# A change to a kernel

A Trainium2 kernel in raw Bass. Each change is traced through the code before it is run; then its result is given, and at the end why.

## The inputs

From the reference program:

~~~python
D_MODEL = 2048
BATCH = 1
SEQ = 512
DEPTH = 1
MEM_LEN = 256
HEAD_DIM = 128
N_CONV_GROUPS = 4
CONV_W = N_CONV_GROUPS * HEAD_DIM
CONV_K = 31
N_FOX_HEADS = 8
FOX_W = N_FOX_HEADS * HEAD_DIM
N_MEM_HEADS = 4
MEM_W = N_MEM_HEADS * HEAD_DIM
MIX_W = CONV_W + FOX_W + MEM_W
Q_BLOCK = 128
EPS = 1e-6
FORGET_BIAS_INIT = 2.0
SPLITS = (
    CONV_W,
    2 * CONV_W,
    3 * CONV_W,
    3 * CONV_W + FOX_W,
    3 * CONV_W + 2 * FOX_W,
    3 * CONV_W + 3 * FOX_W,
    3 * CONV_W + 3 * FOX_W + N_FOX_HEADS,
    3 * CONV_W + 4 * FOX_W + N_FOX_HEADS,
    3 * CONV_W + 4 * FOX_W + N_FOX_HEADS + MEM_W,
)
D_IN = 3 * CONV_W + 4 * FOX_W + N_FOX_HEADS + 2 * MEM_W
CHUNK = 64
MIX_WIDTH = D_MODEL
ATT_WIDTH = MIX_WIDTH // 2
HG_WIDTH = MIX_WIDTH - ATT_WIDTH
ATT_HEAD_DIM = 128
ATT_HEADS = ATT_WIDTH // ATT_HEAD_DIM
ATT_LEFT_CHUNKS = 8
ATT_BAND = ATT_LEFT_CHUNKS + 1
MAX_REL = 128
HG_EXPAND = 128
HG_HEADS = HG_WIDTH // HG_EXPAND
HG_KDIM = HG_EXPAND
def setup_inputs(seed=0):
    out = dict(first_inputs(seed))
    for name, value in second_inputs(seed + 1).items():
        if name != "x":
            out[name + "_2"] = value
    return out
def setup_inputs(seed=0):
    import zlib
    import numpy as np
    out = dict(_drawn_inputs(seed))
    spreads = {}
    factors = {'norm_g': 2.717,
     'mem_norm_g': 8.0,
     'b_f': 52.144,
     'conv_b': 7.751,
     'conv_ln_g': 5.496,
     'conv_ln_b': 8.0,
     'b_ada_2': 5.746,
     'q_norm_g_2': 8.0,
     'k_norm_g_2': 8.0,
     'rel_bias_2': 2.972,
     'lower_bounds_2': 2.842}
    for name, (base, spread) in spreads.items():
        noise = np.random.default_rng([zlib.crc32(name.encode()), seed]).standard_normal(out[name].shape)
        drawn = base * np.exp(spread * noise) if base else spread * noise
        out[name] = __import__('jax').numpy.asarray(drawn.astype(out[name].dtype))
    for name, factor in factors.items():
        out[name] = (out[name] * factor).astype(out[name].dtype)
    return out
~~~

## The kernel

This version passes the check below. Parts that the changes do not touch are left out, as marked.

~~~python
from contextlib import ExitStack
import concourse.bass as bass
from concourse import mybir
ALU = mybir.AluOpType
ACT = mybir.ActivationFunctionType
AX_X = mybir.AxisListType.X
F32 = mybir.dt.float32
F32R = mybir.dt.float32r
BF16 = mybir.dt.bfloat16
U16 = mybir.dt.uint16
P = 128
D = 2048
KT = D // P
S = 512
# ... lines 15 to 27 left out
NATT = 8
# ... lines 29 to 57 left out
TILE0 = {}
_t = 0
for _name, (_n, _w) in PHASES.items():
    TILE0[_name] = _t
# ... lines 62 to 75 left out
        self.sem, self.base, self.per = sem, {}, {}
# ... lines 77 to 84 left out
        self.eng, self.sem, self.n = eng, sem, 0
    def step(self, ins):
        self.n += 1
        ins.then_inc(self.sem, 1)
    def settle(self):
        if self.n:
            self.eng.wait_ge(self.sem, self.n)
# ... lines 92 to 97 left out
def build(nc, wt, ada, bias, xT, memT, pw, cols_d, consts_d, starts_d, masks_d, spill, c_row, cum_rows, out):
    ctx = ExitStack()
    with ctx:
        def sb(name, shape, dt=F32, stack=ctx):
            return stack.enter_context(nc.sbuf_tensor(name, shape, dt))
        def sem(name):
            return ctx.enter_context(nc.semaphore(name))
        act_hi = sb("act_hi", [P, KT, S], F32R)
        act_lo = sb("act_lo", [P, KT, S], F32R)
# ... lines 107 to 109 left out
        Y = sb("Y", [P, KT, S])
        raw = sb("raw", [P, 2, D])
        w_hi = sb("w_hi", [P, 2, D], F32R)
        w_lo = sb("w_lo", [P, 2, D], F32R)
# ... lines 114 to 117 left out
        mod = sb("mod", [P, 48])
# ... lines 119 to 121 left out
        gall = sb("gall", [P, KT])
# ... lines 123 to 126 left out
        ssq_a = sb("ssq_a", [P, S])
        ssq_b = sb("ssq_b", [P, S])
        r1 = sb("r1", [P, S])
        wk = sb("wk", [P, 4, S])
        ones_r = sb("ones_r", [P, P], F32R)
        ones, ident = consts[:, 0:P], consts[:, P:2 * P]
# ... lines 133 to 139 stand in the diff
        with ExitStack() as early:
            mem_raw = sb("mem_raw", [P, KT, MEM], F32, early)
# ... lines 142 to 149 left out
        c_all = sb("c_all", [P, D], F32, first)
        cT = ssq_a
# ... lines 152 to 179 left out
        ps_s = ctx.enter_context(nc.psum_tensor("ps_s", [P, 2, S], F32))
# ... lines 181 to 193 left out
        s_raw = [sem("s_raw0"), sem("s_raw1")]
# ... lines 195 to 199 left out
        w_hi_done = sem("w_hi_done")
        w_split = sem("w_split")
        proj_done = sem("proj_done")
        evac = [sem("evac0"), sem("evac1")]
        mem_split = sem("mem_split")
        moving = sem("moving")
        moving_hi = sem("moving_hi")
# ... lines 207 to 250 left out
        squares_ready = Count(sem("squares_ready"), out1=4)
        squares_added = Count(sem("squares_added"), out1=2)
        residual_tile = Count(sem("residual_tile"), out1=2)
# ... lines 254 to 268 left out
        scores_masked = Count(sem("scores_masked"), hg=1)
        kv_full = Count(sem("kv_full"), hg=2)
# ... lines 271 to 280 stand in the diff
                probsT_ready, value_ready, heads_full, heads_done, gate_in, gate_soft, gate_log, gate_sig,
                side_full, side_free, side_in, ln_ready, ln_soft, ln_log, ln_sig, pw_in, pw_full,
# ... lines 283 to 294 left out
        def tile_no(phase, i, j):
            return PHASES[phase][1] * i + (TILE0[phase] + j)
        def half(phase, i, j):
            return PHASES[phase][1] // 2 * i + (TILE0[phase] + j) // 2
        def slot(phase, j):
            return (TILE0[phase] + j) % 2
        def loop(eng, phase, body, peel=0, head=0, order=None):
            n = PHASES[phase][0]
            def once(i):
                if order is not None:
                    order.again()
                body(i)
                if order is not None:
                    order.settle()
            if order is not None:
                order.settle()
            for i in range(head):
                once(i)
            if n - peel - head > 1:
                with eng.Fori(head, n - peel) as i:
                    once(i)
            else:
                peel = n - head
            for i in range(n - peel, n):
                once(i)
        block = ctx.enter_context(nc.Block())
        @block.sync
        def _(sp):
            sp.dma_start(cols[:, :], cols_d).then_inc(s_cols, 16)
            for k in range(4):
                c = slice(k * S, (k + 1) * S)
                sp.dma_start(raw[:, 0, c], wt[0][:, c]).then_inc(s_first[k], 16)
                sp.dma_start(Y[:, k, :], xT[:, k, :]).then_inc(s_early[k], 16)
            sp.dma_start(raw[:, 1, :], wt[1]).then_inc(s_raw[1], 16)
            sp.dma_start(Y[:, 4:8, :], xT[:, 4:8, :]).then_inc(s_x[1], 16)
            sp.wait_ge(s_credits, 1)
            def load(phase, i, j, ahead=3):
# ... lines 332 to 334 left out
                sp.wait_ge(w_split, t + ahead)
                s = (TILE0[phase] + j + ahead) % 2
                sp.dma_start(raw[:, s, :], wt[t + ahead]).then_inc(s_raw[s], 16)
            load("quad", 0, 0, 2)
            for g in (2, 3):
                sp.dma_start(Y[:, 4 * g:4 * g + 4, :], xT[:, 4 * g:4 * g + 4, :]).then_inc(s_x[g], 16)
# ... lines 341 to 353 left out
            def ada_piece(g, slot):
# ... lines 355 to 358 left out
                sp.dma_start(ada_ring[:, slot, :], ada[g]).then_inc(s_ada[slot], 16)
# ... lines 360 to 376 left out
            def out1(i):
                for j in range(2):
                    load("out1", i, j)
                    ada_ahead("out1", i, j)
                    sp.wait_ge(residual_tile.sem, residual_tile.at("out1", i, j + 1))
                    sp.dma_start(spill[2 * i + j], Y[:, 2 * i + j, :]).then_inc(s_store[j], 16)
# ... lines 383 to 385 left out
            def att(i):
                sp.wait_ge(bias_used.sem, bias_used.at("att", i, 0))
                sp.dma_start(bt[:, :], bias[i]).then_inc(s_bias, 16)
# ... lines 389 to 393 left out
            loop(sp, "hg", lambda i: [load("hg", i, j) for j in range(4)])
# ... lines 395 to 399 left out
            def out2(i):
                for j in range(2):
# ... lines 402 to 404 left out
                    if not (isinstance(i, int) and i == 7):
                        sp.dma_start(stage2[:, j, :], spill[2 * i + (2 + j)]).then_inc(s_stage[j], 16)
            loop(sp, "out2", out2, peel=2)
            for j in range(2):
                sp.wait_ge(s_store[j], 16 * 16)
# ... lines 410 to 426 stand in the diff
                    mm(o, wh, lo[:, k, 0:n], start=False, stop=False)
                    last = mm(o, wl, hi[:, k, 0:n], start=False, stop=at == KT - 1)
                    if at == KT - 1:
                        last.then_inc(proj_done, 1)
                    elif used is not None:
                        last.then_inc(used, 1)
                    if hooks and at in hooks:
                        hooks[at]()
# ... lines 435 to 456 left out
            def quad():
                banks = (ps_s[:, 0, :], ps_s[:, 1, :], ps_t[:, 0, :], ps_t[:, 1, :])
                for k in range(KT):
# ... lines 460 to 462 left out
                    elif n == 0:
                        pe.wait_ge(w_split, TILE0["quad"] + g + 2)
                    pe.wait_ge(moving, 1 + k + 1)
                    if k == KT - 1:
                        side("xnorm", 0, 0, x_sum)
                    for m in range(4):
# ... lines 469 to 473 left out
                        if n == 3 and m == 3:
                            last.then_inc(proj_done, 1)
# ... lines 476 to 490 left out
            def scores(phase, i, t, q, k):
                pe.wait_ge(qk_ready.sem, qk_ready.at(phase, i, 1))
                pe.wait_ge(scores_free.sem, scores_free.at(phase, i, max(t - 1, 0)))
                w = P * (t + 1)
                mm(ps_s[:, t % 2, 0:w], q[:, t * P:(t + 1) * P], k[:, 0:w], start=True, stop=True,
                   skip_group_check=True).then_inc(scores_full.sem, 1)
# ... lines 497 to 562 left out
            def channel_sum(k):
                def body():
                    pe.wait_ge(side_in.sem, side_in.at("gate", 0, k + 1))
                    for c in range(NCONV):
                        last = mm(ps_x[:, :], ones, (Y[:, c, :], qkv[:, c, :])[k], start=c == 0, stop=c == NCONV - 1)
                    return last
                return lambda: side("gate", 0, k, body)
            project("gate", 0, 0, hooks={3: channel_sum(0)})
            project("gate", 0, 1, hooks={3: channel_sum(1)})
            project("gate", 0, 2)
            project("gate", 0, 3, used=x_used)
# ... lines 574 to 579 left out
                        last = mm(bank, pwt[:, c, m * P:(m + 1) * P], qkv[:, c, :], start=c == 0, stop=c == NCONV - 1)
                    last.then_inc(pw_full.sem, 1)
            late = [*range(4, KT), *range(4)]
# ... lines 583 to 590 stand in the diff
                mm(ps_x[:, :], ones, ssq_a[:, :], start=True, stop=False)
                pe.wait_ge(squares_ready.sem, squares_ready.at("out1", 7, 3))
                mm(ps_o[:, :], ones, wk[:, 3, :], start=False, stop=True).then_inc(norm2_sum, 1)
# ... lines 594 to 602 stand in the diff
                steps += [(j, k) for j in range(2) for k in range(LEAD, KT)]
# ... lines 604 to 610 stand in the diff
                    last = mm(ps_p[:, s, :], wl, act_hi[:, k, :], start=False, stop=k == KT - 1)
                    if k == KT - 1:
                        last.then_inc(proj_done, 1)
            def att(i):
                q, k, v = qkv2[:, 0, :], qkv2[:, 1, :], qkv2[:, 2, :]
                def square_sum(j):
# ... lines 617 to 623 stand in the diff
                    sums, scored = {4: lambda: square_sum(1)}, (10, 11, 14)
# ... lines 625 to 631 stand in the diff
                                            13: lambda: turn_probs("att", i, 1, tp2[:, 0, :]),
                                            14: lambda: turn_probs("att", i, 2, tp2[:, 0, :]),
                                            15: lambda: turn_probs("att", i, 3, tp2[:, 0, :])})
                weigh("att", i, 3, qkv2[:, 3, :], tp2[:, 1, :])
            loop(pe, "att", att, head=1)
            def hg(i):
                def level(n):
                    def body():
# ... lines 640 to 646 left out
                        for t in range(QT):
                            c = slice(t * P, (t + 1) * P)
                            moving, o = (right[:, c], ps_s[:, 0, c]) if n == 0 else (
# ... lines 650 to 686 left out
                project("hg", i, 3, hooks={0: level(3), 2: level(4), 4: level(5), 6: level(6), 8: level(7),
                                           9: lambda: turn_value("hg", i, 1, hvT[:, :], QT),
                                           11: chunk_states, 13: within, 15: across},
                        used=h_used if isinstance(i, int) and i == 7 else None)
# ... lines 691 to 699 left out
        def _(act):
# ... lines 701 to 703 left out
            def split(phase, i, j, ahead=1):
                t = tile_no(phase, i, j) + ahead
                if isinstance(t, int) and t >= NTILES:
                    return
                s = (TILE0[phase] + j + ahead) % 2
                act.wait_ge(s_raw[s], 16 * (half(phase, i, j + ahead) + 1))
                act.wait_ge(proj_done, t if not isinstance(t, int) else max(t, 1))
                fn(w_hi[:, s, :], raw[:, s, :], ACT.Copy).then_inc(w_hi_done, 1)
# ... lines 712 to 724 left out
            def sigmoid(phase, i, j, k, src, dst):
                if src is None:
                    act.wait_ge(proj_done, tile_no(phase, i, j) + 2)
# ... lines 728 to 735 left out
            def x_hi(g):
                for k in range(4 * g, 4 * g + 4):
                    if g == 0:
                        act.wait_ge(s_first[k], 16)
                        c = slice(k * S, (k + 1) * S)
                        fn(w_hi[:, 0, c], raw[:, 0, c], ACT.Copy).then_inc(first_hi, 1)
# ... lines 742 to 744 left out
                    fn(act_hi[:, k, :], Y[:, k, :], ACT.Identity, scale=col("norm_g", k)).then_inc(moving_hi, 1)
            def x_squares(g):
                for k in range(4 * g, 4 * g + 4):
                    if k >= 2:
                        act.wait_ge(sq_y if k % 2 else sq_x, k // 2)
                    fn(wk[:, k % 2, :], Y[:, k, :], ACT.Square).then_inc(sqs, 1)
            def mem_highs(g):
                act.wait_ge(s_mem[g], 16)
                for k in range(4 * g, 4 * g + 4):
                    fn(mem_hi[:, k, :], mem_raw[:, k, :], ACT.Identity, scale=col("mem_norm_g", k)).then_inc(mem_high, 1)
# ... lines 755 to 768 left out
            rows(r1[:, :], ps_x[:, :], D, wk[:, 3, :]).then_inc(side_free.sem, 1)
# ... lines 770 to 789 left out
            rows(mem_norm, ps_x[:, 0:MEM], D, mem_total).then_inc(side_free.sem, 1)
# ... lines 791 to 799 left out
            def mem(i):
# ... lines 801 to 804 left out
                fn(mkv[:, 1, i, :], ps_x[:, 0:MEM], ACT.Copy).then_inc(side_free.sem, 1)
            loop(act, "mem", mem, head=1)
            act.wait_ge(proj_done, tile_no("mem", 3, 1) + 2)
            act.wait_ge(s_cum_rows, 16)
            act.dma_start(Y[:, 4:4 + NFOX, :], cum_rows.unsqueeze(0).broadcast_to([P, NFOX, S])).then_inc(s_cum_all, 16)
            act.wait_ge(s_c_row, 16)
            act.dma_start(c_all[:, :], c_row.rearrange("p k -> (p k)").unsqueeze(0).broadcast_to([P, D])).then_inc(
# ... lines 812 to 815 left out
            def memh(i):
# ... lines 817 to 819 left out
                fn(qkv[:, 3, 0:MEM], mkv[:, 1, i, :], ACT.Copy).then_inc(value_ready.sem, 1)
                act.wait_ge(max_ready.sem, max_ready.at("memh", i, 1))
                for t in range(QT):
                    e = fn(tp[:, 0, t * MEM:(t + 1) * MEM], ps_s[:, t // 2, t % 2 * MEM:(t % 2 + 1) * MEM], ACT.Exp,
                           bias=stat[:, 1, t:t + 1], accum_out=stat[:, 2, t:t + 1])
# ... lines 825 to 828 left out
                fn(stat[:, 4, 0:1], one_c, ACT.Copy).then_inc(exp_done.sem, 1)
                for j in range(MT):
                    act.wait_ge(probsT_full.sem, probsT_full.at("memh", i, j + 1))
                    fn(tp[:, 1, j * S:(j + 1) * S], ps_t[:, j, :], ACT.Copy).then_inc(probsT_ready.sem, 1)
# ... lines 833 to 839 left out
            fn(cn[:, :, :].rearrange("p t h -> p (t h)"), ps_x[:, 0:QT * NFOX], ACT.Copy).then_inc(side_free.sem, 1)
            def exps(phase, i, t, pr):
                act.wait_ge(max_ready.sem, max_ready.at(phase, i, t + 1))
                e = pr[:, CAUSAL[t]:CAUSAL[t] + P * (t + 1)]
                fn(e, e, ACT.Exp, bias=stat[:, 1, t:t + 1], accum_out=stat[:, 2, t:t + 1]).then_inc(exp_done.sem, 1)
            def probsT(phase, i, j, pt):
# ... lines 846 to 848 left out
                fn(pt[:, CAUSAL_T[j]:CAUSAL_T[j] + n], ps_t[:, j % 2, 0:n], ACT.Identity, scale=scale).then_inc(
                    probsT_ready.sem, 1)
            def value_out(phase, i, j, dst):
                act.wait_ge(proj_done, tile_no(phase, i, j) + 2)
                o.step(fn(dst, ps_p[:, slot(phase, j), :], ACT.Copy))
                o.settle()
                act.sem_inc(evac[slot(phase, j)], 1)
                act.sem_inc(value_ready.sem, 1)
            def value_turned(phase, i, k, dst):
                act.wait_ge(side_full.sem, side_full.at(phase, i, k))
                fn(dst, ps_x[:, :], ACT.Copy).then_inc(side_free.sem, 1)
# ... lines 860 to 888 left out
            def ln_silu(channels):
                for c in (*channels, channels[-1] + 1):
                    if c <= channels[-1]:
                        softplus(qkv[:, c, :], Y[:, c, :]).then_inc(ln_soft.sem, 1)
# ... lines 893 to 902 left out
            def y_hi(order_):
                for k in order_:
                    fn(act_hi[:, k, :], Y[:, k, :], ACT.Copy).then_inc(moving_hi, 1)
            act.wait_ge(heads_done.sem, heads_done.at("fox", 7, 1))
            for k in range(4, KT):
                act.wait_ge(x_used, k + 1) if k < KT - 1 else act.wait_ge(proj_done, tile_no("out1", 0, 0) + 1)
                y_hi([k])
            conv_gate(3)
            split("out1", 0, 0)
# ... lines 912 to 914 left out
            def squares(i, j):
                act.wait_ge(residual_tile.sem, residual_tile.at("out1", i, j + 1))
                act.wait_ge(squares_added.sem, squares_added.at("out1", i, j))
                y, s = Y[:, 2 * i + j, :], j % 2
# ... lines 919 to 921 left out
            def out1(i):
                if not (isinstance(i, int) and i == 0):
                    split("out1", i, 0)
# ... lines 925 to 936 stand in the diff
            o.step(fn(wk[:, 2, :], ps_o[:, :], ACT.Ln, scale=1.0 / D, bias=col("eps_square")))
            o.settle()
            fn(wk[:, 2, :], wk[:, 2, :], ACT.Exp, scale=-0.5).then_inc(norm2_rows.sem, 1)
            for k in range(KT):
                if k == 2:
                    act.wait_ge(side_full.sem, side_full.at("norm2", 0, 1))
                    o.step(fn(r1[:, :], ps_x[:, :], ACT.Ln, scale=1.0 / D, bias=eps_c))
                    o.settle()
# ... lines 945 to 957 stand in the diff
                    if j == 0:
                        act.wait_ge(heads_done.sem, heads_done.at("att", i, 0))
                    src = ps_p[:, slot("att", j), :]
                    if isinstance(i, int) and j == 0:
                        src = qkv2[:, 0, :]
                        o.step(fn(src, ps_p[:, slot("att", j), :], ACT.Copy))
                        o.settle()
                        act.sem_inc(evac[slot("att", j)], 1)
                    o.step(fn(wk[:, 0, :], src, ACT.Square))
                    o.settle()
                    fn(sq2_hi[:, :], wk[:, 0, :], ACT.Copy).then_inc(squares_hi.sem, 1)
                def norm_rows(j):
                    act.wait_ge(side_full.sem, side_full.at("att", i, j + 1))
                    o.step(fn(wk[:, 1, :], ps_x[:, :], ACT.Ln, scale=1.0 / P, bias=eps_c))
                    o.settle()
# ... lines 973 to 979 stand in the diff
                    norm(0)
                    split("att", i, 1)
# ... lines 982 to 986 left out
                    exps("att", i, t, tp2[:, 0, :])
                value_out("att", i, 2, qkv2[:, 2, :])
                split("att", i, 3)
                exps("att", i, 3, tp2[:, 0, :])
# ... lines 991 to 995 left out
            def hg(i):
                split("hg", i, 0)
                act.wait_ge(proj_done, tile_no("hg", i, 0) + 2)
                softplus(wk[:, 1, :], ps_p[:, slot("hg", 0), :]).then_inc(gate_soft.sem, 1)
# ... lines 1000 to 1006 left out
                fn(hd[:, 0, :], wk[:, 0, :], ACT.Ln, scale=hcol[:, 1, bass.ds(i, 1)],
                   bias=hcol[:, 2, bass.ds(i, 1)]).then_inc(forget_log.sem, 1)
# ... lines 1009 to 1022 left out
                fn(hkn[:, :, :].rearrange("p t d -> p (t d)"), ps_x[:, :], ACT.Copy).then_inc(side_free.sem, 1)
# ... lines 1024 to 1029 left out
                if isinstance(i, int):
                    for k in range(KT - 1):
                        act.wait_ge(h_used, k + 1)
                        fn(act_hi[:, k, :], Y[:, k, :], ACT.Copy).then_inc(moving_hi, 1)
# ... lines 1034 to 1036 left out
                fn(sq3_hi[:, :], wk[:, 0, :], ACT.Copy).then_inc(squares_hi.sem, 1)
                if isinstance(i, int):
                    act.wait_ge(proj_done, tile_no("hg", i, 3) + 2)
                    softplus(wk[:, 2, :], ps_p[:, slot("hg", 3), :]).then_inc(gate_soft.sem, 1)
# ... lines 1041 to 1046 left out
                fn(ssq_a[:, :], ssq_a[:, :], ACT.Exp, scale=-0.5).then_inc(rms_rows.sem, 1)
# ... lines 1048 to 1051 left out
            act.wait_ge(proj_done, tile_no("out2", 0, 0) + 1)
            act.wait_ge(heads_done.sem, heads_done.at("hg", 7, 1))
            fn(act_hi[:, KT - 1, :], Y[:, KT - 1, :], ACT.Copy).then_inc(moving_hi, 1)
            def out2(i):
                if not (isinstance(i, int) and i == 0):
                    split("out2", i, 0)
                split("out2", i, 1)
            loop(act, "out2", out2, peel=1, head=1)
        @block.vector
        def _(dve):
            o = Order(dve, own["dve"])
            tt, ts, stt = dve.tensor_tensor, dve.tensor_scalar, dve.scalar_tensor_tensor
# ... lines 1064 to 1066 left out
            def split(phase, i, j, ahead=1):
                t = tile_no(phase, i, j) + ahead
                if isinstance(t, int) and t >= NTILES:
                    return
# ... lines 1071 to 1084 stand in the diff
                dve.wait_ge(gate_sig.sem, gate_sig.at(phase, i, k))
            dve.wait_ge(s_credits, 1)
            dve.wait_ge(s_cols, 16)
            def x_lo(g):
                for k in range(4 * g, 4 * g + 4):
                    if g == 0:
                        dve.wait_ge(first_hi, k + 1)
                        c = slice(k * S, (k + 1) * S)
                        last = tt(w_lo[:, 0, c], raw[:, 0, c], w_hi[:, 0, c].bitcast(F32), ALU.subtract)
                        last.then_inc(first_split, 1)
                    dve.wait_ge(moving_hi, 1 + k + 1)
                    stt(act_lo[:, k, :], Y[:, k, :], col("norm_g", k), act_hi[:, k, :].bitcast(F32), ALU.mult,
                        ALU.subtract).then_inc(moving, 1)
                if g == 0:
                    dve.wait_ge(first_split, 4)
                    dve.sem_inc(w_split, 1)
                    dve.sem_inc(w_hi_done, 1)
# ... lines 1102 to 1114 left out
            def log_sigmoid_z(phase, i, k, z, dst):
                dve.wait_ge(gate_soft.sem, gate_soft.at(phase, i, k))
                stt(dst, z, 0.0, dst, ALU.min, ALU.subtract).then_inc(gate_log.sem, 1)
                dve.wait_ge(gate_sig.sem, gate_sig.at(phase, i, k))
            def mem_lows(g):
                for k in range(4 * g, 4 * g + 4):
                    dve.wait_ge(mem_high, k + 1)
                    dve.wait_ge(mem_sq, k + 1)
                    stt(mem_lo[:, k, :], mem_raw[:, k, :], col("mem_norm_g", k), mem_hi[:, k, :].bitcast(F32), ALU.mult,
                        ALU.subtract).then_inc(mem_split, 1)
# ... lines 1125 to 1142 left out
            tt(hcol[:, 4, :], l1, hcol[:, 0, :], ALU.subtract).then_inc(conv_in, 1)
            banks = (ps_s[:, 0, :], ps_s[:, 1, :], ps_t[:, 0, :], ps_t[:, 1, :])
            dve.wait_ge(side_free.sem, side_free.at("xnorm", 0, 1))
            for n in range(2):
                dve.wait_ge(quad_done, 2 * n + 1)
                gate_z("quad", 0, n + 1, banks[2 * n], wk[:, 1, :])
                dve.wait_ge(proj_done, 5) if n else dve.wait_ge(quad_done, 2)
# ... lines 1150 to 1155 left out
            def conv(i):
# ... lines 1157 to 1159 left out
                dve.wait_ge(proj_done, tile_no("conv", i, 0) + 2)
# ... lines 1161 to 1167 left out
                dve.wait_ge(proj_done, tile_no("conv", i, 1) + 2)
# ... lines 1169 to 1172 left out
            dve.wait_ge(evac[slot("conv", 1)], half("conv", 1, 1) + 2)
# ... lines 1174 to 1185 left out
            dve.wait_ge(proj_done, tile_no("flog", 0, 0) + 2)
# ... lines 1187 to 1197 left out
            dve.tensor_tensor_scan(cT[0:NFOX, :], wk[0:NFOX, 3, :], wk[0:NFOX, 2, :], 0.0, ALU.mult,
                                   ALU.add).then_inc(side_in.sem, 1)
            def mem_value(i):
                s0 = slot("mem", 0)
                dve.wait_ge(proj_done, tile_no("mem", i, 0) + 2)
# ... lines 1203 to 1212 left out
            stt(c_act[:, :], col("c_2", 0, KT), 0.0, c_act[:, :], ALU.min, ALU.subtract).then_inc(gate_log.sem, 1)
# ... lines 1214 to 1293 left out
            def ada_step(phase, i, j):
                per, g0 = ADA_PER[phase], ADA_G0[phase]
                for n in range(sum(ADA_AT[phase][:j]), sum(ADA_AT[phase][:j + 1])):
                    w = ada_ring[:, n % 2, :]
                    dve.wait_ge(s_ada[n % 2], 8 * per * i + 16 * ((g0 + n) // 2 + 1))
                    dve.tensor_tensor_reduce(
                        out=w, in0=w, in1=c_all[:, n % 2 * ADA_PIECE:(n % 2 + 1) * ADA_PIECE], scale=1.0, scalar=0.0,
                        op0=ALU.mult, op1=ALU.add, accum_out=halves[:, n:n + 1]).then_inc(ada_used, 1)
# ... lines 1302 to 1311 left out
            def fox(i):
# ... lines 1313 to 1315 left out
                dve.wait_ge(proj_done, tile_no("fox", i, 0) + 2)
                do(stt(qkv[:, 0, :], ps_p[:, slot("fox", 0), :], SCALE, r1[:, :], ALU.mult, ALU.mult))
                dve.sem_inc(evac[slot("fox", 0)], 1)
# ... lines 1319 to 1322 left out
                dve.wait_ge(proj_done, tile_no("fox", i, 1) + 2)
                do(tt(qkv[:, 1, :], ps_p[:, slot("fox", 1), :], r1[:, :], ALU.mult))
                dve.sem_inc(evac[slot("fox", 1)], 1)
# ... lines 1326 to 1339 left out
                tt(Y[:, 4 + i, :], ps_o[:, :], wk[:, 3, :], ALU.mult).then_inc(heads_done.sem, 1)
# ... lines 1341 to 1344 left out
            def conv_gate(j):
                dve.wait_ge(proj_done, tile_no("gate", 0, j) + 2)
                gate_z("gate", 0, j + 1, ps_p[:, slot("gate", j), :], wk[:, 1, :])
                dve.sem_inc(evac[slot("gate", j)], 1)
# ... lines 1349 to 1369 left out
            def ln_silu(channels):
                for c in (*channels, channels[-1] + 1):
                    if c <= channels[-1]:
                        dve.wait_ge(ln_soft.sem, ln_soft.at("gate", 0, c + 1))
                        stt(qkv[:, c, :], Y[:, c, :], 0.0, qkv[:, c, :], ALU.min, ALU.subtract).then_inc(ln_log.sem, 1)
# ... lines 1375 to 1386 left out
            def y_lo(order_):
                for k in order_:
                    lows[0] += 1
                    dve.wait_ge(moving_hi, 1 + KT + lows[0])
                    tt(act_lo[:, k, :], Y[:, k, :], act_hi[:, k, :].bitcast(F32), ALU.subtract).then_inc(moving, 1)
# ... lines 1392 to 1403 left out
            do(tt(hcol[:, 5, :], hcol[:, 3, :], hcol[:, 4, :], ALU.add))
            do(dve.reciprocal(hcol[:, 5, :], hcol[:, 5, :]))
            do(tt(hcol[:, 0, :], hcol[:, 3, :], hcol[:, 5, :], ALU.mult))
            do(ts(hcol[:, 1, :], hcol[:, 0, :], -1.0, 1.0, ALU.mult, ALU.add))
            do(ts(hcol[:, 2, :], hcol[:, 0, :], LB_LEAST, None, ALU.max))
            do(ts(gall[:, :], mod[:, KT:2 * KT], 1.0, None, ALU.add))
            do(tt(gall[:, :], gall[:, :], col("norm_g_2", 0, KT), ALU.mult))
            tt(c_act[:, :], col("final_g", 0, KT), col("final_g", 0, KT), ALU.mult).then_inc(gain_square, 1)
            do(tt(gall[:, :], gall[:, :], col("final_g", 0, KT), ALU.mult))
            do(ts(hcol[:, 6, 0:1], col("q_norm_g_2"), SCALE, None, ALU.mult))
            def out1(i):
                for j in range(2):
                    s = slot("out1", j)
# ... lines 1417 to 1422 stand in the diff
                    o.settle()
# ... lines 1424 to 1447 stand in the diff
                dve.wait_ge(squares_hi.sem, squares_hi.at(phase, i, j + 1))
                tt(lo, wk[:, 0, :], hi.bitcast(F32), ALU.subtract).then_inc(side_in.sem, 1)
            def att(i):
                def normed(j, gcol):
                    dve.wait_ge(rms_rows.sem, rms_rows.at("att", i, j + 1))
                    s = slot("att", j)
                    if isinstance(i, int) and j == 0:
                        do(stt(qkv2[:, j, :], qkv2[:, j, :], gcol, wk[:, 1, :], ALU.mult, ALU.mult))
                    else:
                        do(stt(qkv2[:, j, :], ps_p[:, s, :], gcol, wk[:, 1, :], ALU.mult, ALU.mult))
# ... lines 1458 to 1460 left out
                def add_bias(t, e):
                    w = P * (t + 1)
                    n = min(w, 2 * P)
                    if w > n:
# ... lines 1465 to 1471 stand in the diff
                    square_lo("att", i, 0, sq2_hi[:, :], sq2_lo[:, :])
                    split("att", i, 1)
# ... lines 1474 to 1484 left out
                dve.wait_ge(max_ready.sem, max_ready.at("att", i, 4))
# ... lines 1486 to 1489 left out
                dve.wait_ge(heads_full.sem, heads_full.at("att", i, 1))
                tt(Y[:, i, :], ps_o[:, :], wk[:, 3, :], ALU.mult).then_inc(heads_done.sem, 1)
            loop(dve, "att", att, head=1, order=o)
            o.settle()
            o.again()
            do(dve.memset(hA[:, :, :], 0.0))
# ... lines 1496 to 1502 stand in the diff
                square_lo("hg", i, 0, sq3_hi[:, :], sq3_lo[:, :])
                y2_lo(range(11, KT - 1))
                s, t = slot("hg", 3), tile_no("out2", 0, 1)
                w = slot("out2", 1)
                dve.wait_ge(gate_soft.sem, gate_soft.at("hg", i, 3))
                stt(wk[:, 2, :], ps_p[:, s, :], 0.0, wk[:, 2, :], ALU.min, ALU.subtract).then_inc(gate_log.sem, 1)
                dve.wait_ge(s_raw[w], 16 * (half("out2", 0, 1) + 1))
                dve.wait_ge(proj_done, t)
                dve.tensor_copy(w_hi[:, w, :], raw[:, w, :]).then_inc(w_hi_done, 1)
                dve.wait_ge(rms_rows.sem, rms_rows.at("hg", i, 1))
                do(stt(wk[:, 0, :], ps_o[:, :], col("hg_norm_g_2"), ssq_a[:, :], ALU.mult, ALU.mult))
# ... lines 1514 to 1516 left out
                tt(Y[:, 8 + i, :], wk[:, 0, :], wk[:, 3, :], ALU.mult).then_inc(heads_done.sem, 1)
                dve.wait_ge(w_hi_done, t + 2)
                tt(w_lo[:, w, :], raw[:, w, :], w_hi[:, w, :].bitcast(F32), ALU.subtract).then_inc(w_split, 1)
            def hg(i):
# ... lines 1521 to 1532 left out
                dve.tensor_tensor_scan(hb[:, :], starts[:, :], hd[:, 0, :], 0.0, ALU.mult, ALU.add).then_inc(decay_ready.sem, 1)
                dve.wait_ge(decay_ready.sem, decay_ready.at("hg", i, 1))
                def diff(n):
# ... lines 1536 to 1540 left out
                    tt(blocks(hd[:, n % 2, :], width), b, r, ALU.subtract).then_inc(level_diff.sem, 1)
# ... lines 1542 to 1589 left out
                tt(Y[:, 8 + i, :], wk[:, 2, :], wk[:, 3, :], ALU.mult).then_inc(heads_done.sem, 1)
# ... lines 1591 to 1595 left out
            def out2(i):
                for j in range(2):
# ... lines 1598 to 1604 left out
                    dve.wait_ge(proj_done, tile_no("out2", i, j) + 2)
# ... lines 1606 to 1612 left out
        def _(pool):
# ... lines 1614 to 1619 left out
            pool.sem_inc(s_raw[0], 16)
# ... lines 1621 to 1630 left out
            for k in range(KT):
# ... lines 1632 to 1639 left out
                else:
# ... lines 1641 to 1643 left out
                    o.step(tt(mem_total, mem_total, mem_norm, ALU.add))
                    o.settle()
                    pool.sem_inc(mem_added, 1)
            def out1(i):
                for j in range(1 if isinstance(i, int) and i == 7 else 2):
                    pool.wait_ge(squares_ready.sem, squares_ready.at("out1", i, 2 * j + 2))
                    o.step(tt(ssq_a[:, :], ssq_a[:, :], wk[:, j, :], ALU.add))
                    o.step(tt(ssq_b[:, :], ssq_b[:, :], wk[:, 2 + j, :], ALU.add))
# ... lines 1652 to 1661 stand in the diff
                    if n == 0:
                        pool.wait_ge(side_full.sem, side_full.at("hg", i, 0))
                        o.step(tt(hkd[:, :], hk[:, :], hd[:, 0, :], ALU.mult))
# ... lines 1665 to 1688 left out
def kernel(**inputs):
# ... lines 1690 to 1751 left out
    bias = np.empty((NATT, P, 2 * P + 1), np.float32)
# ... lines 1753 to 1779 left out
~~~

## The check

Each version is built for the chip and then run in the instruction-level simulator with its race detector on. The run must end, and the outputs must be finite and agree with the reference within bounds. A version can fail by a data race, a semaphore race, a deadlock, NaN or inf, wrong values, a read of memory that it has not written, or a refusal by the build. The simulator fills memory that was never written with NaN and refuses most reads of bytes that still belong to an earlier tile.

## Change 1, to the kernel above

~~~diff
--- before.py
+++ after.py
@@ -133,7 +133,7 @@
         causal_b = masks[:, 0, :]
         def col(name, k=0, n=1):
             return cols[:, COLS[name][0] + k:COLS[name][0] + k + n]
-        h_ring = ((wk[:, 0, :], ssq_a[:, :]), (wk[:, 1, :], wk[:, 3, :]))
+        h_ring = (wk[:, 0, :], wk[:, 1, :], ssq_a[:, :], wk[:, 3, :])
         one_c, eps_c = col("one"), col("eps")
         mkv = sb("mkv", [P, 2, NMEMH, MEM])
         ada_ring = mkv[:, :, :, :].rearrange("p a h m -> p a (h m)")
@@ -271,10 +271,13 @@
         states_ready = Count(sem("states_ready"), hg=1)
         s_out = sem("s_out")
         s_starts = sem("s_starts")
-        h_full = sem("h_full")
         x_used = sem("x_used")
         h_used = sem("h_used")
-        h_odd = sem("h_odd")
+        o_used = sem("o_used")
+        quarter_hi = sem("quarter_hi")
+        quarter_split = sem("quarter_split")
+        half_hi = sem("half_hi")
+        half_split = sem("half_split")
         credited = [w_hi_done, w_split, proj_done, *evac, moving, moving_hi] + [
             c.sem for c in (
                 qk_ready, scores_full, scores_free, max_ready, exp_done, probs_ready, probsT_full,
@@ -410,17 +413,21 @@
         @block.tensor
         def _(pe):
             mm = pe.matmul
-            def project(phase, i, j, hi=act_hi, lo=act_lo, n=S, order=range(KT), hooks=None, use=None, used=None):
+            def project(phase, i, j, hi=act_hi, lo=act_lo, n=S, order=range(KT), hooks=None, use=None, used=None,
+                        halved=False):
                 s = slot(phase, j)
-                pe.wait_ge(w_split, tile_no(phase, i, j) + 2)
+                if halved:
+                    pe.wait_ge(half_split, 1)
+                else:
+                    pe.wait_ge(w_split, tile_no(phase, i, j) + 2)
                 pe.wait_ge(evac[s], half(phase, i, j) + 1)
                 for at, k in enumerate(order):
                     if use == "y":
                         pe.wait_ge(moving, 1 + KT + at + 1)
-                    elif use == "h":
-                        pe.wait_ge(h_odd, at // 2 + 1) if at % 2 else pe.wait_ge(moving, 1 + 2 * KT + at // 2 + 1)
+                    elif halved and at == KT // 2:
+                        pe.wait_ge(w_split, tile_no(phase, i, j) + 2)
                     elif use == "y2":
-                        pe.wait_ge(moving, 1 + 2 * KT + KT // 2 + at + 1)
+                        pe.wait_ge(moving, 1 + 3 * KT + at + 1)
                     wh, wl = w_hi[:, s, k * P:(k + 1) * P], w_lo[:, s, k * P:(k + 1) * P]
                     o = ps_p[:, s, 0:n]
                     mm(o, wh, hi[:, k, 0:n], start=at == 0, stop=False)
@@ -583,8 +590,11 @@
             def out1(i):
                 first = isinstance(i, int) and i == 0
                 project("out1", i, 0, order=late, use="y", hooks={10: pointwise} if first else None)
-                project("out1", i, 1, order=late, use="y")
-            loop(pe, "out1", out1, head=1)
+                if isinstance(i, int) and i == 7:
+                    project("out1", i, 1, used=o_used)
+                else:
+                    project("out1", i, 1, order=late, use="y")
+            loop(pe, "out1", out1, head=1, peel=1)
             def both_sums():
                 pe.wait_ge(squares_added.sem, squares_added.at("out1", 7, 1))
                 mm(ps_o[:, :], ones, ssq_b[:, :], start=True, stop=False)
@@ -594,9 +604,9 @@
                 pe.wait_ge(squares_ready.sem, squares_ready.at("out1", 7, 4))
                 return mm(ps_x[:, :], ones, wk[:, 1, :], start=False, stop=True)
             side("norm2", 0, 0, both_sums)
-            LEAD = 10
+            LEAD = 13
             def first_pair():
-                pe.wait_ge(w_split, tile_no("att", 0, 1) + 2)
+                pe.wait_ge(w_split, tile_no("att", 0, 0) + 2)
                 for j in range(2):
                     pe.wait_ge(evac[slot("att", j)], half("att", 0, j) + 1)
                 steps = [(j, k) for k in range(LEAD) for j in range(2)]
@@ -604,7 +614,11 @@
                 for j, k in steps:
                     s = slot("att", j)
                     if j == 0:
-                        pe.wait_ge(h_odd, k // 2 + 1) if k % 2 else pe.wait_ge(moving, 1 + 2 * KT + k // 2 + 1)
+                        pe.wait_ge(moving, 1 + 2 * KT + k + 1)
+                    elif k == 12:
+                        pe.wait_ge(w_split, tile_no("att", 0, 1) + 2)
+                    elif k % 4 == 0:
+                        pe.wait_ge(quarter_split, k // 4 + 1)
                     wh, wl = w_hi[:, s, k * P:(k + 1) * P], w_lo[:, s, k * P:(k + 1) * P]
                     mm(ps_p[:, s, :], wh, act_hi[:, k, :], start=k == 0, stop=False)
                     mm(ps_p[:, s, :], wh, act_lo[:, k, :], start=False, stop=False)
@@ -617,7 +631,7 @@
                     side("att", i, j, sum_rows(sq2_hi[:, :], sq2_lo[:, :], "att", i, j))
                 if isinstance(i, int):
                     first_pair()
-                    sums, scored = {1: lambda: square_sum(0), 6: lambda: square_sum(1)}, (11, 12, 15)
+                    sums, scored = {3: lambda: square_sum(0), 9: lambda: square_sum(1)}, (13, 14, 15)
                 else:
                     project("att", i, 0)
                     project("att", i, 1, hooks={4: lambda: square_sum(0)})
@@ -625,7 +639,8 @@
                 project("att", i, 2, hooks={**sums,
                                             scored[0]: lambda: scores("att", i, 0, q, k),
                                             scored[1]: lambda: scores("att", i, 1, q, k),
-                                            scored[2]: lambda: scores("att", i, 2, q, k)})
+                                            scored[2]: lambda: scores("att", i, 2, q, k)},
+                        halved=isinstance(i, int))
                 project("att", i, 3, hooks={1: lambda: scores("att", i, 3, q, k),
                                             4: lambda: turn_value("att", i, 2, v, QT),
                                             12: lambda: turn_probs("att", i, 0, tp2[:, 0, :]),
@@ -925,12 +940,20 @@
                     squares(i, -1)
                 split("out1", i, 1)
                 squares(i, 0)
+                if isinstance(i, int) and i == 7:
+                    act.wait_ge(s_raw[1], 16 * (half("att", 0, 1) + 1))
+                    for q in range(3):
+                        act.wait_ge(o_used, 4 * q + 4)
+                        c = slice(q * S, (q + 1) * S)
+                        fn(w_hi[:, 1, c], raw[:, 1, c], ACT.Copy).then_inc(quarter_hi, 1)
             act.wait_ge(gain_square, 1)
             o.step(fn(c_act[:, :], c_act[:, :], ACT.Ln, bias=eps_c))
             o.settle()
             o.step(fn(c_act[:, :], c_act[:, :], ACT.Exp, scale=0.5))
-            loop(act, "out1", out1, head=1, order=o)
+            loop(act, "out1", out1, head=1, peel=1, order=o)
             squares(8, -1)
+            act.wait_ge(proj_done, tile_no("out1", 7, 1) + 2)
+            fn(w_hi[:, 1, 3 * S:4 * S], raw[:, 1, 3 * S:4 * S], ACT.Copy).then_inc(w_hi_done, 1)
             o.settle()
             o.again()
             act.wait_ge(norm2_sum, 1)
@@ -945,13 +968,7 @@
                     act.sem_inc(side_free.sem, 1)
                     o.step(fn(r1[:, :], r1[:, :], ACT.Exp, scale=-0.5))
                 act.wait_ge(norm2_tiles.sem, norm2_tiles.at("norm2", 0, k + 1))
-                h = h_ring[k % 2][k // 2 % 2]
-                if k % 2 == 0:
-                    fn(act_hi[:, k, :], h, ACT.Identity, bias=mod[:, k:k + 1]).then_inc(moving_hi, 1)
-                else:
-                    o.step(fn(h, h, ACT.Identity, bias=mod[:, k:k + 1]))
-                    o.settle()
-                    fn(act_hi[:, k, :], h, ACT.Copy).then_inc(h_full, 1)
+                fn(act_hi[:, k, :], h_ring[k % 4], ACT.Identity, bias=mod[:, k:k + 1]).then_inc(moving_hi, 1)
             def att(i):
                 def norm(j):
                     act.wait_ge(proj_done, tile_no("att", i, j) + 2)
@@ -973,7 +990,10 @@
                     act.sem_inc(side_free.sem, 1)
                     fn(wk[:, 1, :], wk[:, 1, :], ACT.Exp, scale=-0.5).then_inc(rms_rows.sem, 1)
                 if isinstance(i, int):
-                    split("att", i, 1)
+                    act.wait_ge(s_raw[0], 16 * (half("att", 0, 2) + 1))
+                    act.wait_ge(proj_done, tile_no("att", 0, 0) + 2)
+                    fn(w_hi[:, 0, 0:D // 2], raw[:, 0, 0:D // 2], ACT.Copy).then_inc(half_hi, 1)
+                    fn(w_hi[:, 0, D // 2:D], raw[:, 0, D // 2:D], ACT.Copy).then_inc(w_hi_done, 1)
                     norm(0)
                 else:
                     split("att", i, 0)
@@ -1071,14 +1091,9 @@
                 s = (TILE0[phase] + j + ahead) % 2
                 dve.wait_ge(w_hi_done, t + 2)
                 tt(w_lo[:, s, :], raw[:, s, :], w_hi[:, s, :].bitcast(F32), ALU.subtract).then_inc(w_split, 1)
-            def split_whole(phase, i, j, ahead=1):
-                t = tile_no(phase, i, j) + ahead
-                s = (TILE0[phase] + j + ahead) % 2
-                dve.wait_ge(s_raw[s], 16 * (half(phase, i, j + ahead) + 1))
-                dve.wait_ge(proj_done, t)
-                dve.tensor_copy(w_hi[:, s, :], raw[:, s, :]).then_inc(w_hi_done, 1)
-                dve.wait_ge(w_hi_done, t + 2)
-                tt(w_lo[:, s, :], raw[:, s, :], w_hi[:, s, :].bitcast(F32), ALU.subtract).then_inc(w_split, 1)
+            def split_part(s, c, done, n, count):
+                dve.wait_ge(done, n)
+                tt(w_lo[:, s, c], raw[:, s, c], w_hi[:, s, c].bitcast(F32), ALU.subtract).then_inc(count, 1)
             def log_sigmoid(phase, i, j, k, dst):
                 dve.wait_ge(gate_soft.sem, gate_soft.at(phase, i, k))
                 stt(dst, ps_p[:, slot(phase, j), :], 0.0, dst, ALU.min, ALU.subtract).then_inc(gate_log.sem, 1)
@@ -1417,6 +1432,9 @@
                     if not (isinstance(i, int) and i + j == 0):
                         split("out1", i, j)
                     ada_step("out1", i, j)
+                    if isinstance(i, int) and i + j == 8:
+                        for q in range(3):
+                            split_part(1, slice(q * S, (q + 1) * S), quarter_hi, q + 1, quarter_split)
                     dve.wait_ge(proj_done, tile_no("out1", i, j) + 2)
                     dve.wait_ge(s_stage[j], 16 * i + 16)
                     o.step(tt(Y[:, 2 * i + j, :], ps_p[:, s, :], stage1[:, j, :], ALU.add))
@@ -1424,24 +1442,28 @@
                     dve.sem_inc(evac[s], 1)
                     dve.sem_inc(residual_tile.sem, 1)
                 ada_out("out1", i)
-            loop(dve, "out1", out1, head=1, order=o)
+            loop(dve, "out1", out1, head=1, peel=1, order=o)
             o.settle()
             o.again()
-            split_whole("att", 0, 0)
+            split_part(1, slice(3 * S, 4 * S), w_hi_done, tile_no("att", 0, 1) + 2, w_split)
             dve.wait_ge(norm2_rows.sem, norm2_rows.at("norm2", 0, 1))
-            def h_lo(k):
-                dve.wait_ge(moving_hi, 1 + 2 * KT + k // 2 + 1)
-                stt(act_lo[:, k, :], h_ring[0][k // 2 % 2], mod[:, k:k + 1], act_hi[:, k, :].bitcast(F32), ALU.add,
-                    ALU.subtract).then_inc(moving, 1)
-            for k in range(KT):
+            def h_scaled(k):
                 if k == 1:
                     dve.wait_ge(side_full.sem, side_full.at("norm2", 0, 1))
                 if k >= 4:
-                    dve.wait_ge(h_odd, k // 2 - 1) if k % 2 else dve.wait_ge(moving, 1 + 2 * KT + k // 2 - 1)
-                stt(h_ring[k % 2][k // 2 % 2], Y[:, k, :], gall[:, k:k + 1], wk[:, 2, :], ALU.mult, ALU.mult).then_inc(
+                    dve.wait_ge(moving, 1 + 2 * KT + k - 3)
+                stt(h_ring[k % 4], Y[:, k, :], gall[:, k:k + 1], wk[:, 2, :], ALU.mult, ALU.mult).then_inc(
                     norm2_tiles.sem, 1)
-                if k % 2:
-                    h_lo(k - 1)
+            def h_lo(k):
+                dve.wait_ge(moving_hi, 1 + 2 * KT + k + 1)
+                stt(act_lo[:, k, :], h_ring[k % 4], mod[:, k:k + 1], act_hi[:, k, :].bitcast(F32), ALU.add,
+                    ALU.subtract).then_inc(moving, 1)
+            h_scaled(0)
+            h_scaled(1)
+            for k in range(KT):
+                h_lo(k)
+                if k + 2 < KT:
+                    h_scaled(k + 2)
             for j in range(2):
                 dve.wait_ge(s_store[j], 16 * 8)
             def square_lo(phase, i, j, hi, lo):
@@ -1465,7 +1487,8 @@
                         o.step(ts(e[:, 0:w - n], ps_s[:, t % 2, 0:w - n], bt[:, 2 * P:2 * P + 1], None, ALU.add))
                     return tt(e[:, w - n:w], ps_s[:, t % 2, w - n:w], bt[:, 2 * P - n:2 * P], ALU.add)
                 if isinstance(i, int):
-                    split("att", i, 1)
+                    split_part(0, slice(0, D // 2), half_hi, 1, half_split)
+                    split_part(0, slice(D // 2, D), w_hi_done, tile_no("att", 0, 2) + 2, w_split)
                     square_lo("att", i, 0, sq2_hi[:, :], sq2_lo[:, :])
                 else:
                     split("att", i, 0)
@@ -1496,7 +1519,7 @@
             dve.wait_ge(s_starts, 16)
             def y2_lo(tiles):
                 for k in tiles:
-                    dve.wait_ge(moving_hi, 1 + 2 * KT + KT // 2 + k + 1)
+                    dve.wait_ge(moving_hi, 1 + 3 * KT + k + 1)
                     tt(act_lo[:, k, :], Y[:, k, :], act_hi[:, k, :].bitcast(F32), ALU.subtract).then_inc(moving, 1)
             def last_head(i):
                 y2_lo(range(11))
@@ -1652,10 +1675,6 @@
                     o.settle()
                     pool.sem_inc(squares_added.sem, 1)
             loop(pool, "out1", out1, peel=1, order=o)
-            for n in range(KT // 2):
-                pool.wait_ge(h_full, n + 1)
-                tt(act_lo[:, 2 * n + 1, :], h_ring[1][n % 2], act_hi[:, 2 * n + 1, :].bitcast(F32),
-                   ALU.subtract).then_inc(h_odd, 1)
             def hg(i):
                 for n in range(NLEV):
                     pool.wait_ge(level_exps.sem, level_exps.at("hg", i, n + 1))
~~~

### Trace

**1. The diff, hunk by hunk.**
- `h_ring` becomes four flat buffers: wk0, wk1, ssq_a, wk3.
- `h_full` and `h_odd` go. `o_used`, `quarter_hi`, `quarter_split`, `half_hi` and `half_split` come, all uncredited.
- `project` gains `halved`, and "y2" waits at `1 + 3 * KT`.
- PE out1: peeled, and the last tile runs in natural order with `used=o_used`.
- `LEAD` goes from 10 to 13, and `first_pair` has new weight waits.
- PE att(0): hooks move to 3/9 and 13/14/15, with att(0,2) halved.
- ACT: three quarters of w_hi slot 1 inside out1(7), the fourth after the loop. All h tiles signal `moving_hi`. Tile att(0,2) is split in halves.
- DVE: `split_part` replaces `split_whole`, plus new `h_scaled`/`h_lo` and y2 counts.
- Pool: the odd-tile block is removed.

**2. Numbering.** Let A = `tile_no("att",0,0)`. The literal slots make A even: A-2 = out1(7,0), A-1 = out1(7,1), A+1 = att(0,1), A+2 = att(0,2). Tile t is split at w_split t+2, and projected at proj_done t+2.

**3. Is raw slot 1 loaded before the quarters?** SP `load("out1", 7, 0)` has t+3 = A+1 and waits for w_split A+1, which is tile A-1 split, the previous holder of slot 1. DVE gives that in out1(7), j=0. ACT then waits for `s_raw[1]` at `half("att",0,1) + 1`, the same formula as `split`. DVE inherits that order through `quarter_hi`.

**4. Can a quarter overwrite weights still being read?** PE A-1 goes k = 0..15, and the third matmul of each of the first 15 increments `o_used`. ACT q=0 waits for 4 (k 0..3 done), q=1 for 8, q=2 for 12. A quarter is 512 columns, four k. The increment sits on the `wl` matmul, after both `wh` ones, and the Trainium skill's TensorE page has matmuls completing in program order. So w_hi is free, and w_lo too once `quarter_hi` arrives. The fourth quarter waits for proj_done `tile_no("out1",7,1) + 2` = A+1. An older DVE read of w_hi slot 1 (tile A-1's low part) precedes w_split A+1, for which PE waited.

**5. Does natural order drop a needed wait?** Out1(7,1) has no `use="y"`, but PE already passed `moving >= 1 + KT + 16` in out1(7,0) and earlier. All sixteen tiles were present then.

**6. Deadlock in out1(7)?** ACT does split(7,0), squares of tile 13, split(7,1), squares of tile 14, then waits for `o_used`. PE A-1 needs w_split A+1 and evac slot 1 from out1(6,1), both earlier. DVE j=1 does the split of A (ACT's part is already issued), then waits for `quarter_hi` 1..3, then for proj_done A+1. PE depends on neither wait, so nothing cycles. `i + j == 8` under int i is true only for (7,1). The other int visit, i=0, never reaches 8.

**7. Peeling.** With n=8, head=1, peel=1, the loop runs 0, Fori(1,7), 7. The formulas take ints. The printed special cases test `i == 0` explicitly. `ada_out`, `Order.again` and part of `squares` are left out.

**8. w_hi_done and w_split counts.** Tile A brings A+2. ACT's fourth quarter brings w_hi_done A+3, and DVE waits for `tile_no("att",0,1) + 2` = A+3 and increments w_split to A+3. Next, ACT's second half makes A+4, and DVE waits for `tile_no("att",0,2) + 2` = A+4. One increment per tile stays true, so later waits do not shift.

**9. Raw refill.** SP reloads raw slot 1 at w_split A+3. The DVE reads of quarters 0..2 carry only `quarter_split`. The PSUM page calls the VectorE queue strict FIFO, and a later DVE step in out1(7,1) was awaited by `o.settle()` before the fourth quarter issues. ACT's own reads precede its w_hi_done increment, for which DVE waits. For slot 0 the half reads precede the w_split A+4 increment on the same FIFO engine. This last order rests on FIFO completion alone.

**10. first_pair.** Tile A waits for w_split A+2. For j=1: k=0 waits for `quarter_split` 1, k=4 for 2, k=8 for 3, k=12 for w_split A+3. Does k=12 fall in the interleaved part in the right order? `LEAD` 13 includes it, and k=13..15 follow. Each j=1 step runs after j=0 with the same k, so h is present. Tile A ends before A+1, keeping proj_done order.

**11. The h ring.** h_scaled(0) writes wk0. Its Pool read is behind `squares_added(7,1)`, then `norm2_sum`, then `norm2_rows`. h_scaled(1) waits for side_full, so the matmuls reading wk1 and ssq_a are done. wk3's matmul raised `norm2_sum`. At k=4 the wait is moving `1 + 2KT + 1`, which is h_lo(0) finished, and h_lo(0) waited for ACT's read. At k=15 it is `1 + 2KT + 12`, h_lo(11), the same buffer. Each is already issued, since h_scaled(k+2) follows h_lo(k). h_lo reads DVE's own write, ordered through norm2_tiles and moving_hi.

**12. ACT in norm2.** act_hi is overwritten only after proj_done A+1. Is the r1 Exp, once settled in the odd branch, now loose? The next settle waits for the accumulated step count, in att's `norm(0)` at the latest, and no printed read of r1 falls between.

**13. Removed Pool block.** It alone produced `h_odd`. All printed waiters are replaced. Pool's next work waits for level_exps in hg. Lows now all count on `moving`, 1+3KT after h. PE "y2" and `y2_lo` both use it, and ACT gives moving_hi KT per phase as well.

**14. att(0) halves.** ACT waits for s_raw[0] at half(att,0,2)+1 and proj_done A+2, so slot 0 is free. Half 0 is 1024 columns, k 0..7. PE waits for half_split 1, then at `at == 8` for w_split A+4. DVE does both halves before square_lo, while the sums sit at hooks 3 and 9. Hook 3 needs norm(0), which needs only tile A and frees PSUM slot 0. Hook 9 needs norm(1) from tile A+1, already projected. Scores at 13, 14, 15 follow hook 9, whose result qk_ready needs. The ACT and DVE lines between are partly left out, but their printed dependencies point only backwards. ACT's write of wk0 is behind proj_done A+2, hence behind h_lo(15).

**15. Operands and resources.** The new instructions are ACT copies and DVE subtracts on SBUF, column slices of forms already used. The semaphore total grows by three; the full list is not printed.

**16. Weighing.** No fault follows from the printed lines. The riskiest new access is ACT overwriting w_hi slot 1 while PE still projects from it, closed by `act.wait_ge(o_used, 4 * q + 4)` with natural order. Residual risk lies in the left-out lines and in step 9's FIFO order. The forecast is that it will pass.

Verdict before the run: it passes the check (chance of passing: 84 in 100).

### Result

The version failed with a data race.

~~~text
RaceCondition: Single-core race (core 0)
READ(raw) without proper synchronization with prior op WRITE(raw) that updates s_raw0 to 656, but this READ only waited on s_raw0 >= 640. The prior op is SDMA packets on HWDGE queue of SP (qSPDynamicHW) engines 0,1,2,3,4,5,6,7,8,9,10,11,12,13,14,15 (#228 on engine 0).
Prior Instruction I-422 :  SP DMACopy out=[dt.float32@raw_set:[[4096, 128], [1, 2048]], R64[SP_bcreg0_lo:SP_bcreg0_hi]] in=[dt.float32@wt_dram_set:R[SP_tmp_420][[2048, 128], [1, 2048]], R64[SP_bcreg0_lo:SP_bcreg0_hi]] queue=qSPDynamicHW mode=Copy oob_is_err=True cce_op=AluOpType.bypass single_packet=False ant_dge_precooked=True  update:S[s_raw0]+=16
Current Instruction I-4695 : ACT Activation wait:S[proj_done]>=79 out=[dt.float32r@w_hi_set:[[4096, 128], [1, 1024]]] in=[dt.float32@raw_set:[[4096, 128], [1, 1024]], 0, 1, 0] func=ActivationFunctionType.Copy  update:S[half_hi]++1
~~~

## Trying a fix

The ACT read of `raw` that raises `half_hi` waited for `s_raw0 >= 640`, while SP's load raises it to 656. Its `proj_done >= 79` is `tile_no("att", 0, 0) + 2`, so that tile is 77, odd: att(0,0), att(0,1), att(0,2) use slots 1, 0, 1. Count 640 on `s_raw0` is tile 78; 656 is tile 80, released at `w_split` 80 by the fourth quarter. The new line `act.wait_ge(s_raw[0], ...)` and its copies take slot 0 for tile 79. The quarters have the mirror slip: literal 1 overwrites tile 77's weights with tile 79's. A repair must give both ACT and DVE the slot of the named tile. `slot("att", 1)` and `slot("att", 2)` do so at every place; raising the count would read tile 80's weights.

~~~diff
--- before.py
+++ after.py
@@ -942,9 +942,9 @@
                 squares(i, 0)
                 if isinstance(i, int) and i == 7:
-                    act.wait_ge(s_raw[1], 16 * (half("att", 0, 1) + 1))
+                    act.wait_ge(s_raw[slot("att", 1)], 16 * (half("att", 0, 1) + 1))
                     for q in range(3):
                         act.wait_ge(o_used, 4 * q + 4)
                         c = slice(q * S, (q + 1) * S)
-                        fn(w_hi[:, 1, c], raw[:, 1, c], ACT.Copy).then_inc(quarter_hi, 1)
+                        fn(w_hi[:, slot("att", 1), c], raw[:, slot("att", 1), c], ACT.Copy).then_inc(quarter_hi, 1)
             act.wait_ge(gain_square, 1)
             o.step(fn(c_act[:, :], c_act[:, :], ACT.Ln, bias=eps_c))
@@ -954,5 +954,5 @@
             squares(8, -1)
             act.wait_ge(proj_done, tile_no("out1", 7, 1) + 2)
-            fn(w_hi[:, 1, 3 * S:4 * S], raw[:, 1, 3 * S:4 * S], ACT.Copy).then_inc(w_hi_done, 1)
+            fn(w_hi[:, slot("att", 1), 3 * S:4 * S], raw[:, slot("att", 1), 3 * S:4 * S], ACT.Copy).then_inc(w_hi_done, 1)
             o.settle()
             o.again()
@@ -991,8 +991,9 @@
                     fn(wk[:, 1, :], wk[:, 1, :], ACT.Exp, scale=-0.5).then_inc(rms_rows.sem, 1)
                 if isinstance(i, int):
-                    act.wait_ge(s_raw[0], 16 * (half("att", 0, 2) + 1))
+                    act.wait_ge(s_raw[slot("att", 2)], 16 * (half("att", 0, 2) + 1))
                     act.wait_ge(proj_done, tile_no("att", 0, 0) + 2)
-                    fn(w_hi[:, 0, 0:D // 2], raw[:, 0, 0:D // 2], ACT.Copy).then_inc(half_hi, 1)
-                    fn(w_hi[:, 0, D // 2:D], raw[:, 0, D // 2:D], ACT.Copy).then_inc(w_hi_done, 1)
+                    s = slot("att", 2)
+                    fn(w_hi[:, s, 0:D // 2], raw[:, s, 0:D // 2], ACT.Copy).then_inc(half_hi, 1)
+                    fn(w_hi[:, s, D // 2:D], raw[:, s, D // 2:D], ACT.Copy).then_inc(w_hi_done, 1)
                     norm(0)
                 else:
@@ -1435,5 +1436,5 @@
                     if isinstance(i, int) and i + j == 8:
                         for q in range(3):
-                            split_part(1, slice(q * S, (q + 1) * S), quarter_hi, q + 1, quarter_split)
+                            split_part(slot("att", 1), slice(q * S, (q + 1) * S), quarter_hi, q + 1, quarter_split)
                     dve.wait_ge(proj_done, tile_no("out1", i, j) + 2)
                     dve.wait_ge(s_stage[j], 16 * i + 16)
@@ -1446,5 +1447,5 @@
             o.settle()
             o.again()
-            split_part(1, slice(3 * S, 4 * S), w_hi_done, tile_no("att", 0, 1) + 2, w_split)
+            split_part(slot("att", 1), slice(3 * S, 4 * S), w_hi_done, tile_no("att", 0, 1) + 2, w_split)
             dve.wait_ge(norm2_rows.sem, norm2_rows.at("norm2", 0, 1))
             def h_scaled(k):
@@ -1488,6 +1489,6 @@
                     return tt(e[:, w - n:w], ps_s[:, t % 2, w - n:w], bt[:, 2 * P - n:2 * P], ALU.add)
                 if isinstance(i, int):
-                    split_part(0, slice(0, D // 2), half_hi, 1, half_split)
-                    split_part(0, slice(D // 2, D), w_hi_done, tile_no("att", 0, 2) + 2, w_split)
+                    split_part(slot("att", 2), slice(0, D // 2), half_hi, 1, half_split)
+                    split_part(slot("att", 2), slice(D // 2, D), w_hi_done, tile_no("att", 0, 2) + 2, w_split)
                     square_lo("att", i, 0, sq2_hi[:, :], sq2_lo[:, :])
                 else:
~~~

Tile 78 now waits for `s_raw[0]` at 640 and its quarters follow PE's reads of tile 76 in slot 0; tile 79 waits for `s_raw[1]` at 640 and its halves follow tile 77 in slot 1. No count moves. Raw reloads still rest on DVE finishing its earlier parts in order, and left-out lines may hide a second fault that the race stopped from showing. A pass is likely. Chance of passing: 86 in 100.

The patched version passed the check.

The run confirms that the halves and quarters pass with the computed slots; no run tested the two groups separately, and the patched version was not run on a chip. The patch cures the fault: it changes which buffers are read and written, adds no wait and gives up no part of the change. The order of raw reloads behind DVE's earlier parts drew no complaint. The printed lines show no other place to mend.

## Why change 1 failed

The deciding rule comes from `return (TILE0[phase] + j) % 2`: a tile's buffer, its load count and its release count must all belong to the same tile. Before the change, `split` and `split_whole` took `s` from `(TILE0[phase] + j + ahead) % 2` and the count from `half(phase, i, j + ahead)`, so the two agreed whatever the parity.

A chip (not run) would be harmed, since the code itself selects the wrong weights; the DMA page adds that data has landed only at the full increment.

The trace in hindsight. Step 2 went wrong: "The literal slots make A even" took the change's literals as proof of the parity they needed.

The printed code allows a count. `D_IN` is 1536 + 4096 + 8 + 1024 = 6664, or 52 full tiles of 128 plus the 8 forget columns, the single `"flog", 0, 0` tile: 53. The memory keys and values add 8 (`tile_no("mem", 3, 1)`), and out1 adds 16. Att then likely starts at 77, which agrees with the message.

Steps 3, 4, 6, 9, 10 and 14 inherit the error. In step 3, raw slot 1 holds tile 79, not 78. In step 4, `o_used` counts reads in slot 0, so it does not free slot 1. In step 6, the `evac` that out1(7,1) needs is slot 0's, which leaves the deadlock conclusion unchanged. In step 9, the tile 80 refill goes to slot 0, which the halves still read. In step 10, j=1 reads slot 0, where the quarters were never written. In step 14, the `proj_done` wait frees slot 1 rather than the slot 0 from which PE still projects tile 78, and norm(0) frees PSUM slot 1. Step 16's "No fault follows from the printed lines" is false for the same reason, and the `o_used` wait it names guards the other slot.

In the patched version the waits of steps 3, 4 and 14 guard the buffers that the copies use.

To carry over. When a change replaces a computed ring slot with a literal, either keep the computed slot or establish the tile number independently and check its parity on the loader, the splitter and the reader, instead of inferring it from the literal.
